# A change to a kernel

A Trainium2 kernel in raw Bass. Each change is traced through the code before it is run; then its result is given, and at the end why.

## The inputs

From the reference program:

~~~python
D_MODEL = 1024
BATCH = 1
SEQ = 1024
DEPTH = 2
DEC_BATCH = 8
DEC_SEQ = 8
PAST_LEN = 2048
PAGE_SIZE = 128
N_A_LAYERS = DEPTH // 2
N_B_LAYERS = DEPTH - N_A_LAYERS
A_HEADS = 8
A_DQK = D_MODEL // 16
A_DV = D_MODEL // A_HEADS
A_CHUNK = 64
A_F_BIAS_LO = 3.0
A_F_BIAS_HI = 6.0
B_HEADS = 8
B_D_NOPE = 128
B_D_ROPE = 64
B_D_V = 128
B_KV_RANK = D_MODEL // 4
B_Q_RANK = D_MODEL // 2
Q_BLOCK = 128
ROPE_THETA = 10000.0
ATTN_SCALE = (B_D_NOPE + B_D_ROPE) ** -0.5
N_EXPERTS = 16
N_GROUPS = 4
EXPERTS_PER_GROUP = N_EXPERTS // N_GROUPS
TOP_K = 2
D_EXPERT = D_MODEL // 2
MOE_BLOCK = 128
ALPHA = (2 * DEPTH) ** 0.25
BETA = (8 * DEPTH) ** -0.25
EPS = 1e-6
kernel_name = 'yoco_mlstm_mla_grouped_moe_decoder_step'
f32 = jnp.float32
~~~

The reference program's inputs, by name, type and shape:

~~~text
x_prompt: float32 [1, 1024, 1024]
x_sample: float32 [8, 8, 1024]
cache_latent: float32 [160, 128, 256]
cache_krope: float32 [160, 128, 64]
page_table: int32 [8, 16]
state_C: float32 [1, 8, 8, 64, 128]
state_n: float32 [1, 8, 8, 64]
state_m: float32 [1, 8, 8]
c_prompt: float32 [1, 1024]
c_sample: float32 [8, 1024]
ada_w: float32 [2, 1024, 6144]
ada_b: float32 [2, 6144]
ln_g: float32 [2, 2, 1024]
ln_b: float32 [2, 2, 1024]
a_w_in: float32 [1, 1024, 3088]
a_b_gates: float32 [1, 16]
a_norm_g: float32 [1, 1024]
a_w_out: float32 [1, 1024, 1024]
b_w_kv_a: float32 [1024, 320]
b_kv_norm_g: float32 [256]
b_w_uk: float32 [256, 8, 128]
b_w_uv: float32 [256, 8, 128]
b_w_dq: float32 [1, 1024, 512]
b_q_norm_g: float32 [1, 512]
b_w_uq: float32 [1, 512, 1536]
b_w_o: float32 [1, 1024, 1024]
router_w: float32 [1024, 16]
router_b: float32 [16]
e_w_gate: float32 [2, 16, 1024, 512]
e_w_up: float32 [2, 16, 1024, 512]
e_w_down: float32 [2, 16, 512, 1024]
~~~

## The kernel

This version passes the check below. Parts that the changes do not touch are left out, as marked.

~~~python
from contextlib import ExitStack
import math
import numpy as np
import concourse.bass as bass
from concourse import mybir
F32 = mybir.dt.float32
F32R = mybir.dt.float32r
I32 = mybir.dt.int32
ALU = mybir.AluOpType
ACT = mybir.ActivationFunctionType
AX = mybir.AxisListType.X
P = 128
D = 1024
KD = D // P
HALF = 512
SEQ = 1024
BATCHES, STEPS = 8, 8
NSAMP = BATCHES * STEPS
N = SEQ + NSAMP
PT = SEQ // P
# ... lines 21 to 35 left out
FE = 512
FT = FE // P
ROWS = P // 2
SLOTS = E + (2 * N - 3 * (ROWS + 1)) // P
# ... lines 40 to 51 left out
    at = (layer * 6 + which) * D
# ... lines 53 to 59 left out
    for _ in range(n):
# ... lines 61 to 66 left out
        def sb(n, s, d=F32):
            return ctx.enter_context(nc.sbuf_tensor(f"in_{n}", s, d))
        def sem(n):
            return nc.alloc_semaphore(f"in_{n}")
        mods_at = -(-nc.sbuf_base // 32) * 32
        room, moved = sb("gate_room", [P, 4 * D]), sb("moved", [P, D])
        hh = sb("h_upper", [P, KD, SEQ], F32R)
        hx = nc.alloc_sbuf_tensor_at("in_h", [P, KD, SEQ], F32, offset=nc.sbuf_base)
        hl = sb("h_lower", [P, KD, SEQ], F32R)
        hxS = nc.alloc_sbuf_tensor_at("in_h_sample", [P, KD, 2 * NSAMP], F32, offset=nc.sbuf_base)
        hS = sb("h_sample_halves", [P, KD, 2 * NSAMP], F32R)
        raw = sb("w_raw", [P, 2, HALF])
        halves_at = nc.sbuf_base
        wh, wl = sb("w_upper", [P, 2, KD, HALF], F32R), sb("w_lower", [P, 2, KD, HALF], F32R)
# ... lines 81 to 94 left out
        s_gw, s_gh, s_T, s_xT, s_h, s_hh, s_hl, s_hi, s_lo, s_mm, s_ev, s_gm, s_ge, s_gt, s_gc = (sem(x) for x in (
            "gate_weights_loaded", "gate_upper", "x_turned", "xT_copied", "hT_ready", "hT_upper", "hT_lower", "w_upper",
            "w_lower", "tile_summed", "tile_out", "gates_summed", "gates_out", "gates_turned", "gates_copied"))
        s_zero, s_id, s_tri, s_const = (sem(x) for x in ("zeroed", "ident_loaded", "tri_loaded", "constants_loaded"))
        s_x = [sem(f"x_loaded{j}") for j in range(5)]
# ... lines 100 to 102 left out
        s_st = [sem("stored_even"), sem("stored_odd"), sem("stored_sample")]
        s_c, s_exp, s_silu = sem("c_loaded"), sem("c_exp"), sem("silu_ready")
# ... lines 105 to 112 left out
        s_args, s_exps, s_dd, s_back, s_gst = (sem(x) for x in (
            "exp_args", "exps_ready", "decay_diag", "turned_back", "gates_stored"))
        CS, NC = STEPS, PT + BATCHES
        at = [g.x_at + 6 * D * 4, mods_at]
# ... lines 117 to 244 left out
        def lower(v, c, i, par):
            v.wait_ge(s_hi, KD * c + i * 2 + par + 1)
            at = (slice(None), c % 2, bass.ds(i * 2 + par, 1), slice(None))
            nc.vector.tensor_tensor(wl[at].rearrange("p o n -> p (o n)"), raw[:, par, :],
                                    wh[at].rearrange("p o n -> p (o n)").bitcast(F32), ALU.subtract).then_inc(s_lo, 1)
# ... lines 250 to 727 left out
def stage_mlstm(nc, g):
    ORDER = (0, PT) + tuple(range(1, PT))
    LAST = len(ORDER) - 1
    S = ORDER.index(PT)
    with nc.cleanup_on_exit(), ExitStack() as ctx:
        def sb(n, s, d=F32):
            return ctx.enter_context(nc.sbuf_tensor(f"m_{n}", s, d))
        def sem(n):
            return nc.alloc_semaphore(f"m_{n}")
# ... lines 737 to 763 left out
        wh, wl = ([g.o_w[k][:, z, :] for k in range(KD)] for z in range(2))
# ... lines 765 to 780 left out
        s_cs, s_st, s_dec = sem("state_loaded"), sem("states_stored"), sem("state_decayed")
# ... lines 782 to 784 left out
        s_ng, s_side, s_hi, s_lo, s_mh, s_ml, s_out = (sem(x) for x in (
            "out_norm_loaded", "out_side_loaded", "out_w_upper", "out_w_lower", "mix_upper", "mix_lower", "tile_projected"))
# ... lines 787 to 807 left out
        def head_at(h, rows=slice(0, P)):
# ... lines 809 to 1356 left out
def stage_out_proj(nc, g, layer, weight, x_prompt, x_sample):
    with nc.cleanup_on_exit(), ExitStack() as ctx:
        def sb(n, s, d=F32):
            return ctx.enter_context(nc.sbuf_tensor(f"o{layer}_{n}", s, d))
        def sem(n):
            return nc.alloc_semaphore(f"o{layer}_{n}")
# ... lines 1363 to 1370 left out
        raw = sb("w_raw", [P, 2, D])
# ... lines 1372 to 1379 left out
        psR = ctx.enter_context(nc.psum_tensor(f"o{layer}_psR", [P, HALF], F32))
# ... lines 1381 to 1390 left out
            mix_halves, gate = [sb(f"mix_halves{z}", [P, 2, KD, P], F32R) for z in range(2)], sb("gate", [P, D])
# ... lines 1392 to 1394 left out
        READ = 1 if EARLY else 0
        wh, wl = ([halves[k][:, z, :] for k in range(KD)] for z in range(2))
# ... lines 1397 to 1399 left out
        s_hi, s_lo, s_ld, s_gate, s_rw, s_mh, s_ml, s_Y, s_read, s_mean, s_sd, s_h2, s_T, s_hT, s_R, s_done = (
            sem(x) for x in ("w_upper", "w_lower", "side_loaded", "gate_loaded", "router_loaded", "mix_upper",
                             "mix_lower", "y_summed", "y_read", "mean_ready", "deviation", "h2_ready", "h2_turned", "h2T_ready",
                             "logits_summed", "logits_out"))
# ... lines 1404 to 1406 left out
        s_st = [sem("h2_stored0"), sem("h2_stored1")]
# ... lines 1408 to 1411 left out
        FILL = 4
        @block.sync
        def _(sp):
# ... lines 1415 to 1442 left out
            for t in range(TILES):
# ... lines 1444 to 1447 left out
                if layer == 0 and first < PLACES:
                    more = min(FILL, PLACES - first) * P
# ... lines 1450 to 1455 left out
        def _(pe):
            T = nc.tensor
            def project(t, ks):
# ... lines 1459 to 1464 left out
                for k in ks:
                    if t == 0:
                        pe.wait_ge(s_lo, k + 1)
                    up, lw = mh[par][:, k, 0:n], ml[par][:, k, 0:n]
# ... lines 1469 to 1595 left out
        def _(v):
# ... lines 1597 to 1611 left out
            def lower(t):
                n, par = rows_of(t), t % 2
                v.wait_ge(s_mh, t + 1 - SPLIT)
                V.tensor_tensor(ml[par][:, :, 0:n], g.mixT[:, :, t * P:t * P + n], mh[par][:, :, 0:n].bitcast(F32),
                                ALU.subtract).then_inc(s_ml, 1)
# ... lines 1617 to 1685 left out
def stage_experts(nc, g, layer):
    with nc.cleanup_on_exit(), ExitStack() as ctx:
        def sb(n, s, d=F32):
            return ctx.enter_context(nc.sbuf_tensor(f"e{layer}_{n}", s, d))
        def sem(n):
            return nc.alloc_semaphore(f"e{layer}_{n}")
        UNIT = KD * FE
# ... lines 1693 to 1717 stand in the diff
        s_used = [sem(f"weights_used{z}") for z in range(3)]
        s_tok, s_ask, s_x, s_xt, s_xh, s_xl, s_xu = (sem(n) for n in (
            "tokens_ready", "rows_asked", "rows_gathered", "rows_turned", "xT_upper", "xT_lower", "xT_half_used"))
        s_silu, s_hid, s_ht, s_hh, s_hl, s_out, s_st, s_end = (sem(n) for n in (
            "silu_ready", "hidden_ready", "hidden_turned", "hT_upper", "hT_lower", "y_out", "y_stored", "passed"))
# ... lines 1723 to 1729 stand in the diff
            "hT_copied", "y_out", "y_stored"))
        block = ctx.enter_context(nc.Block())
        GATE, UP, DOWN = range(3)
        at = [routing_at]
        def scratch(n, shape, d=F32):
            t = nc.alloc_sbuf_tensor_at(f"e{layer}_{n}", shape, d, offset=at[0])
# ... lines 1736 to 1739 left out
        sc, sel, work = scratch("scores", sh3), scratch("sel", sh3), scratch("work", sh3)
# ... lines 1741 to 1745 left out
        both, place = scratch("both", [P, TILES + 1, E], F32R), scratch("place", sh3)
        before, every = scratch("before", [P, P], F32R), scratch("every", [P, P], F32R)
        more, least = scratch("more", [P, E, TILES]), scratch("least", [P, E, TILES])
# ... lines 1749 to 1756 left out
        slotf, restf = scratch("slot_float", [P, TABLE]), scratch("rests", [P, TABLE])
        assert at[0] <= routing_at + 2 * UNIT * 4
# ... lines 1759 to 1770 stand in the diff
                                     partf[:, 1, k * TILES + lo:k * TILES + hi].unsqueeze(2).broadcast_to(shape),
                                     ALU.is_equal)
        def slots(eng, body):
            used = table(eng, g.slots_used, 0)
            with eng.Fori(0, SLOTS - 1) as b:
                with eng.If(used > b + 1):
                    body(b)
                with eng.Else():
                    eng.sem_inc(s_end, 1)
        @block.sync
# ... lines 1781 to 1792 stand in the diff
            sp.dma_start(rb[:], g.router_b.broadcast_to([P, E])).then_inc(s_ld, 16)
            sp.dma_start(counts[:], g.const["counts"]).then_inc(s_ld, 16)
# ... lines 1795 to 1825 stand in the diff
                                         g.mods[0:1, (6 + SHIFT1) * D:(7 + SHIFT1) * D])):
# ... lines 1827 to 1833 left out
        def _(po):
            def gather(rows):
                nc.gpsimd.indirect_dma_start(xg[:], None, g.h2, bass.IndirectOffsetOnAxis(rows, axis=0)
                                             ).then_inc(s_x, 16)
# ... lines 1838 to 1840 left out
            def take(column, j):
                nc.gpsimd.tensor_copy(tok[:, j:j + 1], tokens[:, bass.ds(column, 1)])
                po.drain()
            def gather_rest(b, h):
                take(h + (SLOTS - 1), 1)
                po.wait_ge(s_xt, b + 1)
                po.sem_inc(s_end, 1)
# ... lines 1848 to 1869 stand in the diff
            def turn_x(b):
                pe.wait_ge(s_x, 16 * b + 16)
                for k in range(KD):
                    mm = T.transpose(psX[:, k, :], xg[:, k * P:(k + 1) * P], g.ident[:])
                mm.then_inc(s_xt, 1)
            def piece(out, upper, lower, z, c, n, w):
# ... lines 1876 to 1882 left out
            def rows(k):
                return slice(k * FE, (k + 1) * FE)
            def gate(b, half):
                pe.wait_ge(s_xl, b * 2 + half + 1)
                for c in (2 * half, 2 * half + 1):
                    pe.wait_ge(s_lo[GATE], b * PIECES + PIECES + c + 1)
                    mm = piece(psG[:, 0, :], xh, xl, GATE, c, KD // PIECES, rows)
                if half:
                    mm.then_inc(s_used[GATE], 1)
            def up(b):
                pe.wait_ge(s_hid, b + 1)
                for c in range(PIECES):
                    pe.wait_ge(s_lo[UP], b * PIECES + PIECES + c + 1)
                    mm = piece(psG[:, 1, :], xh, xl, UP, c, KD // PIECES, rows)
# ... lines 1897 to 1903 stand in the diff
                pe.sem_inc(s_end, 1)
# ... lines 1905 to 1931 stand in the diff
                for f in range(FT):
                    mm = T.transpose(psH[:, f, :], hid[:, f * P:(f + 1) * P], g.ident[:])
                mm.then_inc(s_ht, 1)
            def down(b, pieces=range(PIECES)):
                pe.wait_ge(s_hl, b + 1)
                pe.wait_ge(s_out, b + 1)
                for c in pieces:
                    pe.wait_ge(s_lo[DOWN], b * PIECES + PIECES + c + 1)
                    for y2 in range(2):
                        mm = piece(psY[:, y2, :], hh, hl, DOWN, c, 1,
# ... lines 1942 to 1974 stand in the diff
            T.matmul(psY[:, 0, 0:(TILES + 1) * E], before[:], b2, start=True, stop=False)
# ... lines 1976 to 1980 left out
            for j, (k, lo, hi) in enumerate(((0, 0, TILES), (1, 0, 5), (1, 5, TILES))):
                pe.wait_ge(s_row, j + 1)
                for t in range(lo, hi):
                    mm = T.matmul(psH[:, 0, 0:PLACES], hot_row[:, k, t, :], hot_slot[:, k, t, :],
# ... lines 1985 to 1987 left out
            turn_x(0)
            keep_warm(T, g, psG[:, 1, 0:P], 3)
# ... lines 1990 to 2009 stand in the diff
            def copy_x(half):
                S.copy(xh[:, half * 4:half * 4 + 4, :], psX[:, half * 4:half * 4 + 4, :]).then_inc(s_xh, 1)
            def silu(b):
                act.wait_ge(s_used[GATE], b + 1)
                S.activation(hid[:], psG[:, 0, :], ACT.Silu).then_inc(s_silu, 1)
            def copy_hidden(b):
                act.wait_ge(s_ht, b + 1)
                S.copy(hh[:], psH[:]).then_inc(s_hh, 1)
            def store(b):
                act.wait_ge(s_used[DOWN], b + 2)
                act.wait_ge(s_st, 16 * b + 32)
                for z in range(2):
                    S.copy(y[:, z * HALF:(z + 1) * HALF], psY[:, z, :])
                act.drain()
# ... lines 2024 to 2085 stand in the diff
            S.copy(before[:], g.tri[:, 2, :])
# ... lines 2087 to 2089 left out
            upper(GATE, 0)
            upper(UP, 0)
            act.wait_ge(s_xt, 1)
            copy_x(0)
            copy_x(1)
# ... lines 2095 to 2100 stand in the diff
                    slot(b)
# ... lines 2102 to 2123 stand in the diff
        def _(v):
            V = nc.vector
            def lower(z, b, pieces=range(PIECES)):
# ... lines 2127 to 2133 stand in the diff
                at = (slice(None), slice(half * 4, half * 4 + 4), slice(None))
                V.tensor_tensor(xl[at], psX[at], xh[at].bitcast(F32), ALU.subtract).then_inc(s_xl, 1)
            def multiply(b):
                v.wait_ge(s_silu, b + 1)
                v.wait_ge(s_used[UP], b + 1)
                V.tensor_tensor(hid[:], hid[:], psG[:, 1, :], ALU.mult).then_inc(s_hid, 1)
            def lower_hidden(b):
                v.wait_ge(s_hh, b + 1)
# ... lines 2142 to 2173 stand in the diff
                down = g.count_down[:, E - n:E].unsqueeze(1).broadcast_to([P, TILES, n])
# ... lines 2175 to 2178 left out
                V.tensor_tensor(hot, hot, down, ALU.mult)
# ... lines 2180 to 2184 left out
            def tables_of_counts():
                up = g.count_up[:, 0:E]
# ... lines 2187 to 2237 left out
            def count():
# ... lines 2239 to 2318 left out
            V.tensor_scalar(tokens[:], psH[:, 0, 0:PLACES], float(N), None, ALU.add).then_inc(s_tok, 1)
            lower(GATE, 0, range(3))
            lower_x(0, 0)
            lower_x(0, 1)
            lower(GATE, 0, range(3, PIECES))
            weigh()
            v.drain()
            lower(UP, 0)
            slots(v, slot)
# ... lines 2328 to 2338 stand in the diff
            return ctx.enter_context(nc.sbuf_tensor(f"c{layer}_{n}", s, d))
        def sem(n):
            return nc.alloc_semaphore(f"c{layer}_{n}")
# ... lines 2342 to 2345 left out
        lg, lbS, gate = sb("lg", [P, D]), sb("lb_sample", [NSAMP, D]), sb("gate", [P, 2, D])
        lb33, both_rows, ones = sb("lb33", [P, D]), sb("lb_rows", [P, D], F32R), sb("ones_copy", [P, P], F32R)
        ya, yb = sb("ya", [P, RING, D]), sb("yb", [P, RING, D])
        psN = ctx.enter_context(nc.psum_tensor(f"c{layer}_psN", [P, 2, D], F32))
        s_zero, s_lb, s_lg, s_lbS, s_gate, s_gateS, s_row, s_low = (sem(x) for x in (
            "rows_zeroed", "lb_loaded", "lg_loaded", "lb_sample_loaded", "gate_loaded", "gate_sample_loaded",
            "lb_upper", "lb_lower"))
# ... lines 2353 to 2364 stand in the diff
            sp.wait_ge(s_g[0], 32)
            sp.dma_start(lg[:], g.ln_g[r:r + 1, :].broadcast_to([P, D])).then_inc(s_lg, 16)
            sp.wait_ge(s_cen, 1)
            load_mods(sp, g, gate[:, 1, :], layer, GATE2, True, s_gateS)
            sp.dma_start(lbS[:], g.ln_b[r:r + 1, :].broadcast_to([NSAMP, D])).then_inc(s_lbS, 16)
            if last:
                for t in range(PT):
                    sp.wait_ge(s_x, t + 1)
                    sp.dma_start(g.y_prompt[t * P:(t + 1) * P, :], g.x[:, t, :]).then_inc(s_st, 16)
                sp.wait_ge(s_x, TILES)
                sp.dma_start(g.y_sample, g.x[0:NSAMP, PT, :]).then_inc(s_st, 16)
                sp.wait_ge(s_st, 16 * TILES)
# ... lines 2377 to 2404 left out
        def _(act):
            S = nc.scalar
            def first(t):
# ... lines 2408 to 2443 left out
        def _(v):
# ... lines 2445 to 2449 left out
            def both(t):
                n, r = rows_of(t), t % RING
                z = zr[0:n, r, :]
                v.wait_ge(s_first, t + 1)
                V.scalar_tensor_tensor(out=z, in0=yb[0:n, r, :], scalar=g.weight[0:n, 1, t:t + 1], in1=z,
                                       op0=ALU.mult, op1=ALU.add).then_inc(s_both, 1)
            def gated(t):
# ... lines 2457 to 2461 left out
                v.drain()
# ... lines 2463 to 2468 stand in the diff
                v.drain()
# ... lines 2470 to 2505 left out
def stage_combine_latents(nc, g):
# ... lines 2507 to 2509 left out
    with nc.cleanup_on_exit(), ExitStack() as ctx:
        def sb(n, s, d=F32):
            return ctx.enter_context(nc.sbuf_tensor(f"l_{n}", s, d))
        def sem(n):
            return nc.alloc_semaphore(f"l_{n}")
        raw, rows, gate = g.l_raw, g.l_rows, g.l_gate
# ... lines 2516 to 2534 left out
        xh, xl = sb("x_upper", [P, KD, P], F32R), sb("x_lower", [P, KD, P], F32R)
# ... lines 2536 to 2555 left out
        s_T, s_xh, s_xl, s_mm, s_ss, s_ms, s_root, s_nrm, s_post, s_out, s_cql, s_hT, s_hTc = (sem(x) for x in (
            "turned", "x_upper", "x_lower", "projected", "squares_summed", "mean_squares", "roots", "normalised",
# ... lines 2558 to 2563 stand in the diff
            sp.wait_ge(s_g[0], 32)
# ... lines 2565 to 2570 stand in the diff
            sp.dma_start(lb[0:NSAMP, :], g.ln_b[1:2, :].broadcast_to([NSAMP, D])).then_inc(s_ln, 16)
# ... lines 2572 to 2575 left out
            def store(i):
                t, n, par = i, rows_of(i), i % 2
                sp.wait_ge(s_nrm, i + 1)
                sp.dma_start(g.lat[t * P:t * P + n, :], lat[0:n, par, :]).then_inc(s_st[par], 16)
                sp.dma_start(g.krope[t * P:t * P + n, :], kr[0:n, par, 0, :]).then_inc(s_st[par], 16)
# ... lines 2581 to 2696 left out
        def _(act):
# ... lines 2698 to 2707 left out
            def first(i):
# ... lines 2709 to 2791 left out
        def _(v):
# ... lines 2793 to 2808 left out
            def lower(k):
                v.wait_ge(s_up, k + 1)
                v.wait_ge(s_braw, k + 1)
                V.scalar_tensor_tensor(out=wlk[:, k, :], in0=raw[:, k, 0:KVA], scalar=feat[:, 0, k:k + 1],
                                       in1=whk[:, k, :].bitcast(F32), op0=ALU.mult, op1=ALU.subtract)
                V.scalar_tensor_tensor(out=wlq[:, k, :], in0=raw[:, k, KVA:], scalar=gain[:, k:k + 1],
                                       in1=whq[:, k, :].bitcast(F32), op0=ALU.mult, op1=ALU.subtract)
                v.drain()
                v.sem_inc(s_low, 1)
            def gated(i):
# ... lines 2819 to 2828 left out
                V.tensor_tensor(z, z, (gateS if t == PT else gate)[0:n, :], ALU.mult).then_inc(s_gated, 1)
                v.drain()
# ... lines 2831 to 2836 stand in the diff
# ... lines 2837 to 2842 left out
            def offset(i):
# ... lines 2844 to 2849 left out
            def lower_x(i, z):
                n = rows_of(i)
                v.wait_ge(s_xh, 2 * i + z + 1)
                V.tensor_tensor(xl[:, 4 * z:4 * z + 4, 0:n], psT[:, 4 * z:4 * z + 4, 0:n],
                                xh[:, 4 * z:4 * z + 4, 0:n].bitcast(F32), ALU.subtract).then_inc(s_xl, 1)
# ... lines 2855 to 2941 left out
def stage_attend(nc, g):
# ... lines 2943 to 2946 left out
    with nc.cleanup_on_exit(), ExitStack() as ctx:
        def sb(n, s, d=F32):
            return ctx.enter_context(nc.sbuf_tensor(f"a_{n}", s, d))
        def sem(n):
            return nc.alloc_semaphore(f"a_{n}")
# ... lines 2952 to 2971 left out
        xh = g.mixT[:, H - 2, 0:D].rearrange("p (a n) -> p a n", a=2)
# ... lines 2973 to 2976 left out
        psS = ctx.enter_context(nc.psum_tensor("a_psS", [P, 5, HALF], F32))
# ... lines 2978 to 2998 left out
        def rows(z):
# ... lines 3000 to 3016 left out
        def halves(par2, t, i):
# ... lines 3018 to 3439 left out
        def _(v):
            V = nc.vector
            def lower(pair, par2):
                v.wait_ge(s_wh, pair * 2 + par2 + 1)
                V.tensor_tensor(wnl[:], wn[:], wnh[:].bitcast(F32), ALU.subtract).then_inc(s_wl, 1)
                if not par2:
                    v.wait_ge(s_wrh, pair + 1)
                    V.tensor_tensor(wrl[:], wr[:], wrh[:].bitcast(F32), ALU.subtract).then_inc(s_wrl, 1)
# ... lines 3448 to 3458 left out
            def head(pair, par2, more=True):
                h = pair * 2 + par2
                kind = list(tiles(par2))
                def maximum(t, i, c):
# ... lines 3463 to 3465 left out
                    if i is None:
# ... lines 3467 to 3475 left out
                        else:
                            last = nmS[:, (c - 1) % 2:(c - 1) % 2 + 1]
# ... lines 3478 to 3620 left out
def constants():
# ... lines 3622 to 3626 left out
    row, here = 16 * (s // 32) + s % 32, s % 32 < 16
# ... lines 3628 to 3652 left out
def build(nc, ins, const, outs, stages=99):
# ... lines 3654 to 3693 left out
    ctx = ExitStack()
    with ctx:
        def dram(n, s, d=F32):
            return nc.dram_tensor(n, s, d, kind="Internal").ap()
        def sb(n, s, d=F32):
            return ctx.enter_context(nc.sbuf_tensor(n, s, d))
        g.mods = dram("mods", [9, 12 * D])
        g.qkvo = dram("qkvo", [N, A_IN])
        g.MD = dram("M_by_chunk", [TILES, H, P])
# ... lines 3703 to 3708 stand in the diff
        g.x = sb("x", [P, TILES, D])
        g.ones = sb("ones", [P, P])
        g.resident = {}
        for k in RESIDENT:
            shape, _ = CONST_SHAPES[k]
            if k == "tri":
                g.tri_at = -(-nc.sbuf_base // 32) * 32
            g.resident[k] = sb(f"c_{k}", list(shape))
        g.ident = g.resident["ident"]
# ... lines 3718 to 3729 left out
        g.slot_halves = sb("slot_halves", [P, TABLE], I32)
        g.slots_used = sb("slots_used", [P, 1], I32)
        with ExitStack() as gated:
            def gsb(n, s):
                return gated.enter_context(nc.sbuf_tensor(n, s, F32))
            g.gates = gsb("gates", [P, TILES, GATES])
# ... lines 3736 to 3745 left out
            g.o_mix = [nc.alloc_sbuf_tensor_at(f"o0_mix_halves{z}", [P, 2, KD, P], F32R,
                                               offset=top - (3 + z) * unit - D * 4) for z in range(2)]
# ... lines 3748 to 3770 left out
        with nc.sbuf_tensor("mixT1", [P, KD, N], F32) as g.mixT:
            with ExitStack() as attending:
                def asb(n, s):
                    return attending.enter_context(nc.sbuf_tensor(n, s, F32))
# ... lines 3775 to 3792 left out
def kernel(**inputs):
# ... lines 3794 to 3799 left out
    table = constants()
# ... lines 3801 to 3818 left out
~~~

## The check

Each version is built for the chip and then run in the instruction-level simulator with its race detector on. The run must end, and the outputs must be finite and agree with the reference within bounds. A version can fail by a data race, a semaphore race, a deadlock, NaN or inf, wrong values, a read of memory that it has not written, or a refusal by the build. The simulator fills memory that was never written with NaN and refuses most reads of bytes that still belong to an earlier tile.

## Change 1, to the kernel above

~~~diff
--- before.py
+++ after.py
@@ -1693,25 +1693,29 @@
         PIECES = 4
         PC = UNIT // PIECES
         raw_at = -(-nc.sbuf_base // 32) * 32
-        raw = sb("raw", [P, 3, UNIT])
+        raw_gate_up = sb("raw_gate_up", [P, 2, UNIT])
+        sb("aligning", [P, -nc.sbuf_base % 256 // 4])
+        xh, xl = sb("xh", [P, KD, P], F32R), sb("xl", [P, KD, P], F32R)
+        hh, hl = sb("hh", [P, FT, P], F32R), sb("hl", [P, FT, P], F32R)
+        hid = sb("hid", [P, FE])
+        raw_down = sb("raw_down", [P, UNIT])
+        raw = [raw_gate_up[:, 0, :], raw_gate_up[:, 1, :], raw_down[:]]
         wh = sb("wh", [P, 3, UNIT], F32R)
         routing_at = nc.sbuf_base + UNIT * 4
         wl = sb("wl", [P, 3, UNIT], F32R)
         tokens = nc.alloc_sbuf_tensor_at(f"e{layer}_tokens", [P, PLACES], I32, offset=g.tri_at + 3 * P * 4)
         tok = sb("tok", [P, 2], I32)
         xg = sb("xg", [P, D])
-        xh, xl = sb("xh", [P, KD, P], F32R), sb("xl", [P, KD, P], F32R)
-        hid = sb("hid", [P, FE])
-        hh, hl = sb("hh", [P, FT, P], F32R), sb("hl", [P, FT, P], F32R)
         y = sb("y", [P, D])
-        xf = [sb("x_half_low", [P, KD // 2, ROWS]),
-              nc.alloc_sbuf_tensor_at(f"e{layer}_x_half_high", [P, KD // 2, ROWS], F32, offset=g.tri_at)]
-        hf = xf[0][:].rearrange("p k t -> p (k t)").rearrange("p (j c) -> p j c", j=2)
+        parked = g.x[:, PT, :]
+        xr = parked[:, 0:KD * ROWS].rearrange("p (k t) -> p k t", k=KD)
+        hidr, hr = parked[:, HALF:HALF + FE // 2], parked[:, HALF + FE // 2:D]
+        yr = [nc.alloc_sbuf_tensor_at(f"e{layer}_y_rest", [P, FE // 2], F32, offset=g.tri_at), hr]
         psX = ctx.enter_context(nc.psum_tensor(f"e{layer}_psX", [P, KD, P], F32))
         psG = ctx.enter_context(nc.psum_tensor(f"e{layer}_psG", [P, 2, FE], F32))
         psH = ctx.enter_context(nc.psum_tensor(f"e{layer}_psH", [P, FT, P], F32))
         psY = ctx.enter_context(nc.psum_tensor(f"e{layer}_psY", [P, 2, HALF], F32))
-        psS = ctx.enter_context(nc.psum_tensor(f"e{layer}_psS", [P, 2, FE // 2], F32))
+        psR = ctx.enter_context(nc.psum_tensor(f"e{layer}_psR", [P, 2, FE // 2], F32))
         s_raw = [sem(f"weights_loaded{z}") for z in range(3)]
         s_hi = [sem(f"upper_parts{z}") for z in range(3)]
         s_lo = [sem(f"lower_parts{z}") for z in range(3)]
@@ -1723,7 +1727,7 @@
         s_ld, s_e, s_oh, s_cnt, s_num, s_tab = (sem(x) for x in (
             "side_loaded", "exp_ready", "choices", "counted", "tokens_summed", "tables_ready"))
         s_low_tri, s_slot, s_row = (sem(x) for x in ("triangle_ready", "slots_ready", "rows_ready"))
-        s_split = sem("weights_all_split")
+        s_split, s_parked = sem("weights_all_split"), sem("x_parked")
         s_rest = [sem(f"raw_weights_used{z}") for z in range(3)]
         s_rx, s_rt, s_rxf, s_rsilu, s_rhid, s_rht, s_rhf, s_rout, s_rst = (sem(f"rest_{n}") for n in (
             "rows_gathered", "rows_turned", "xT_copied", "silu_ready", "hidden_ready", "hidden_turned",
@@ -1759,12 +1763,13 @@
         def table(eng, t, at):
             least, most = (0, E - 1) if t is g.slot_expert else (1, E + 1) if t is g.slot_halves else (E, SLOTS)
             return eng.value_load(t[0:1, bass.ds(at, 1)], min_val=least, max_val=most)
-        def either(eng, b, whole, both):
-            here, after = (table(eng, g.slot_halves, b + j) for j in range(2))
-            with eng.If(after > here):
-                both(here)
+        def rests(eng, b, n):
+            return [table(eng, g.slot_halves, b + j) for j in range(n + 1)]
+        def with_rest(eng, count, next_count, work):
+            with eng.If(next_count > count):
+                work(count)
             with eng.Else():
-                whole()
+                eng.sem_inc(s_end, 1)
         def hot_rows(v, k, lo, hi):
             shape = [P, hi - lo, P]
             return v.tensor_tensor(hot_row[:, k, lo:hi, :], counts[:, 0:P].unsqueeze(1).broadcast_to(shape),
@@ -1781,12 +1786,12 @@
         def _(sp):
             def fetch(z, e):
                 src = (g.e_gate, g.e_up, g.e_down)[z]
-                sp.dma_start(raw[:, z, :].rearrange("p (k f) -> p k f", k=KD if z < 2 else FT),
+                sp.dma_start(raw[z].rearrange("p (k f) -> p k f", k=KD if z < 2 else FT),
                              src[bass.ds(e, 1)].rearrange("o (k p) f -> p (o k) f", p=P)).then_inc(s_raw[z], 16)
             def load(z, b):
                 e = table(sp, g.slot_expert, b) + layer * E
-                halves = table(sp, g.slot_halves, b)
-                sp.wait_ge(s_rest[z], halves)
+                count = table(sp, g.slot_halves, b)
+                sp.wait_ge(s_rest[z], count)
                 sp.sem_inc(s_end, 1)
                 sp.wait_ge(s_lo[z], b * PIECES + PIECES)
                 fetch(z, e)
@@ -1795,31 +1800,25 @@
             for z in range(3):
                 fetch(z, layer * E)
                 sp.sem_inc(s_rest[z], 1)
+            sp.dma_start(g.x_parked, parked[0:NSAMP, :]).then_inc(s_parked, 16)
             sp.wait_ge(s_tab, 1)
             load(GATE, 1)
             load(UP, 1)
-            def slot(b):
-                def gate_first():
-                    load(GATE, b + 1)
-                    load(DOWN, b)
-                def down_first(_):
-                    load(DOWN, b)
-                    load(GATE, b + 1)
-                either(sp, b, gate_first, down_first)
-                load(UP, b + 1)
             used = table(sp, g.slots_used, 0)
             with sp.Fori(1, SLOTS - 1) as b:
                 with sp.If(used > b + 1):
-                    slot(b)
+                    load(GATE, b + 1)
+                    load(DOWN, b)
+                    load(UP, b + 1)
                 with sp.Else():
                     sp.sem_inc(s_end, 1)
             load(DOWN, used - 1)
             if layer == 0:
                 assert raw_at == g.mix_at and g.l_spare_at <= g.mix_at + 2 * UNIT * 4
                 sp.wait_ge(s_split, 1)
-                halves = table(sp, g.slot_halves, used)
+                count = table(sp, g.slot_halves, used)
                 for z in (GATE, UP):
-                    sp.wait_ge(s_rest[z], halves)
+                    sp.wait_ge(s_rest[z], count)
                     sp.sem_inc(s_end, 1)
                 for j, src in enumerate((g.ln_g[1:2, :], g.ln_b[1:2, :],
                                          g.mods[0:1, (6 + SCALE1) * D:(7 + SCALE1) * D],
@@ -1848,22 +1847,17 @@
                 nc.gpsimd.indirect_dma_start(xg[0:ROWS, :], None, g.h2, bass.IndirectOffsetOnAxis(tok[0:ROWS, 1:2], axis=0)
                                              ).then_inc(s_rx, 16)
             def slot(b):
+                mine, after = rests(po, b + 1, 1)
                 po.wait_ge(s_x, 16 * b + 16)
                 take(b + 1, 0)
-                def whole():
-                    po.wait_ge(s_xt, b + 1)
-                def both(h):
-                    gather_rest(b, h)
-                    po.wait_ge(s_rt, h)
-                either(po, b, whole, both)
+                po.wait_ge(s_xt, b + 1)
+                po.sem_inc(s_ask, 1)
+                po.wait_ge(s_rt, mine)
                 po.sem_inc(s_ask, 1)
                 gather(tok[:, 0:1])
+                with_rest(po, mine, after, lambda h: gather_rest(b + 1, h))
+            with_rest(po, *rests(po, 0, 1), lambda h: gather_rest(0, h))
             slots(po, slot)
-            last = table(po, g.slots_used, 0) - 1
-            def none():
-                po.sem_inc(s_end, 1)
-            po.wait_ge(s_x, 16 * last + 16)
-            either(po, last, none, lambda h: gather_rest(last, h))
         @block.tensor
         def _(pe):
             T = nc.tensor
@@ -1897,7 +1891,7 @@
                     if c == 1:
                         mm.then_inc(s_xu, 1)
                 mm.then_inc(s_used[UP], 1)
-            def column_groups(n):
+            def sides(n):
                 return [slice(z * n, z * n + n) for z in range(2)]
             def turn_rest(h):
                 pe.wait_ge(s_rx, 16 * h)
@@ -1905,27 +1899,35 @@
                 for k in range(KD):
                     mm = T.transpose(psX[:, k, 0:ROWS], xg[0:ROWS, k * P:(k + 1) * P], g.ident[0:ROWS, 0:ROWS])
                 mm.then_inc(s_rt, 1)
-            def gate_up_rest(h):
-                pe.wait_ge(s_rxf, 2 * h)
+            def rest_product(z):
+                for k in range(KD):
+                    for r, c in zip(sides(ROWS), sides(FE // 2)):
+                        mm = T.matmul(psR[r, z, :], xr[:, k, :], raw[z][:, k * FE + c.start:k * FE + c.stop],
+                                      start=(k == 0), stop=(k == KD - 1))
+                mm.then_inc(s_rest[z], 1)
+            def gate_rest(h, stored):
+                pe.wait_ge(s_rout, stored)
+                pe.sem_inc(s_end, 1)
+                pe.wait_ge(s_rxf, h)
+                rest_product(GATE)
+            def up_rest(h):
                 pe.wait_ge(s_rout, h)
-                for z in (GATE, UP):
-                    for k in range(KD):
-                        for r, c in zip(column_groups(ROWS), column_groups(FE // 2)):
-                            mm = T.matmul(psS[r, z, :], xf[k // 4][:, k % 4, :],
-                                          raw[:, z, k * FE + c.start:k * FE + c.stop], start=(k == 0), stop=(k == KD - 1))
-                    mm.then_inc(s_rest[z], 1)
+                rest_product(UP)
             def turn_rest_hidden(h):
                 pe.wait_ge(s_rhid, h)
                 for j in range(2):
-                    mm = T.transpose(psH[:, j, :], hid[:, j * P:(j + 1) * P], g.ident[:])
+                    mm = T.transpose(psR[:, 1, j * P:(j + 1) * P], hidr[:, j * P:(j + 1) * P], g.ident[:])
                 mm.then_inc(s_rht, 1)
-            def down_rest(h):
+            def down_rest(h, gates):
+                pe.wait_ge(s_rsilu, gates)
+                pe.sem_inc(s_end, 1)
                 pe.wait_ge(s_rhf, h)
-                out = psS[:].rearrange("p z f -> p (z f)")
+                out = psR[:].rearrange("p z f -> p (z f)")
                 for f in range(FT):
-                    for r, c in zip(column_groups(ROWS), column_groups(HALF)):
-                        mm = T.matmul(out[r, :], hf[:, f % 2, column_groups(ROWS)[f // 2]],
-                                      raw[:, DOWN, f * D + c.start:f * D + c.stop], start=(f == 0), stop=(f == FT - 1))
+                    at = f % 2 * P + f // 2 * ROWS
+                    for r, c in zip(sides(ROWS), sides(HALF)):
+                        mm = T.matmul(out[r, :], hr[:, at:at + ROWS], raw[DOWN][:, f * D + c.start:f * D + c.stop],
+                                      start=(f == 0), stop=(f == FT - 1))
                 mm.then_inc(s_rest[DOWN], 1)
             def turn_hidden(b):
                 pe.wait_ge(s_hid, b + 2)
@@ -1942,33 +1944,24 @@
                                    lambda k: slice(k * D + y2 * HALF, k * D + (y2 + 1) * HALF))
                 if pieces[-1] == PIECES - 1:
                     mm.then_inc(s_used[DOWN], 1)
-            def with_rest(b, h, more=True):
-                turn_rest(h)
+            def slot(b):
+                here, soon, later = rests(pe, b, 2)
+                pe.wait_ge(s_xl, b * 2 + 2)
+                turn_x(b + 1)
                 up(b)
-                gate_up_rest(h)
+                with_rest(pe, here, soon, up_rest)
+                pe.wait_ge(s_silu, b + 1)
+                gate(b + 1, 0)
                 turn_hidden(b)
-                if more:
-                    turn_x(b + 1)
+                with_rest(pe, here, soon, turn_rest_hidden)
+                gate(b + 1, 1)
+                with_rest(pe, soon, later, turn_rest)
                 down(b, range(2))
-                turn_rest_hidden(h)
+                with_rest(pe, soon, later, lambda h: gate_rest(h, here))
                 down(b, range(2, PIECES))
-                down_rest(h)
-                if more:
-                    pe.wait_ge(s_silu, b + 1)
-                    gate(b + 1, 0)
-                    gate(b + 1, 1)
-            def slot(b):
-                pe.wait_ge(s_xl, b * 2 + 2)
-                def whole():
-                    turn_x(b + 1)
-                    up(b)
-                    pe.wait_ge(s_silu, b + 1)
-                    gate(b + 1, 0)
-                    turn_hidden(b)
-                    gate(b + 1, 1)
-                    down(b)
-                either(pe, b, whole, lambda h: with_rest(b, h))
+                with_rest(pe, here, soon, lambda h: down_rest(h, later - 1))
             pe.sem_inc(s_used[DOWN], 1)
+            pe.sem_inc(s_rt, 1)
             pe.wait_ge(s_oh, 1)
             pe.wait_ge(s_low_tri, 1)
             b2 = both[:].rearrange("p t e -> p (t e)")
@@ -1990,20 +1983,25 @@
             gate(0, 0)
             gate(0, 1)
             pe.wait_ge(s_tab, 1)
+            first = rests(pe, 0, 1)
+            with_rest(pe, *first, turn_rest)
+            with_rest(pe, *first, lambda h: gate_rest(h, h))
             slots(pe, slot)
             last = table(pe, g.slots_used, 0) - 1
-            def whole():
-                up(last)
-                turn_hidden(last)
-                down(last)
-            either(pe, last, whole, lambda h: with_rest(last, h, False))
+            here, soon, later = rests(pe, last, 2)
+            up(last)
+            with_rest(pe, here, soon, up_rest)
+            turn_hidden(last)
+            with_rest(pe, here, soon, turn_rest_hidden)
+            down(last)
+            with_rest(pe, here, soon, lambda h: down_rest(h, later - 1))
         @block.scalar
         def _(act):
             S = nc.scalar
             def upper(z, b, pieces=range(PIECES)):
                 act.wait_ge(s_raw[z], b * 16 + 16)
                 for c in pieces:
-                    S.copy(wh[:, z, c * PC:(c + 1) * PC], raw[:, z, c * PC:(c + 1) * PC]).then_inc(s_hi[z], 1)
+                    S.copy(wh[:, z, c * PC:(c + 1) * PC], raw[z][:, c * PC:(c + 1) * PC]).then_inc(s_hi[z], 1)
             def renew(z, b, used, pieces=range(PIECES)):
                 act.wait_ge(s_used[z], used)
                 upper(z, b, pieces)
@@ -2024,62 +2022,51 @@
                 act.sem_inc(s_out, 1)
                 act.dma_start(g.yrows[bass.ds(b * P, P), :], y[:]).then_inc(s_st, 16)
             def copy_rest(h):
-                act.wait_ge(s_rt, h)
-                for j in range(2):
-                    S.copy(xf[j][:], psX[:, 4 * j:4 * j + 4, 0:ROWS]).then_inc(s_rxf, 1)
+                act.wait_ge(s_rt, h + 1)
+                S.copy(xr, psX[:, :, 0:ROWS]).then_inc(s_rxf, 1)
             def silu_rest(h):
                 act.wait_ge(s_rest[GATE], h + 1)
-                S.activation(hid[:, 0:FE // 2], psS[:, 0, :], ACT.Silu).then_inc(s_rsilu, 1)
+                S.activation(hidr, psR[:, 0, :], ACT.Silu).then_inc(s_rsilu, 1)
             def copy_rest_hidden(h):
+                act.wait_ge(s_rst, 64 * h)
+                act.sem_inc(s_end, 1)
                 act.wait_ge(s_rht, h)
-                S.copy(hf, psH[:, 0:2, :]).then_inc(s_rhf, 1)
-            def store_rest(b, h, rows):
+                S.copy(hr, psR[:, 1, :]).then_inc(s_rhf, 1)
+            def store_rest(h):
                 act.wait_ge(s_rest[DOWN], h + 1)
-                act.wait_ge(s_st, 16 * b + 32)
-                S.copy(rows[:, 0:HALF], psS[:].rearrange("p z f -> p (z f)"))
+                for j in range(2):
+                    S.copy(yr[j][:, :], psR[:, j, :])
                 act.drain()
                 act.sem_inc(s_rout, 1)
                 for z in range(2):
-                    act.dma_start(g.yrows[bass.ds((h + (SLOTS - 1)) * P, ROWS), z * HALF:(z + 1) * HALF],
-                                  rows[z * ROWS:(z + 1) * ROWS, 0:HALF]).then_inc(s_rst, 16)
+                    for j in range(2):
+                        at = z * HALF + j * (HALF // 2)
+                        act.dma_start(g.yrows[bass.ds((h + (SLOTS - 1)) * P, ROWS), at:at + HALF // 2],
+                                      yr[j][z * ROWS:(z + 1) * ROWS, :]).then_inc(s_rst, 16)
             def slot(b, first=False):
-                def whole():
-                    renew(GATE, b + 1, b + 1)
-                    if not first:
-                        store(b - 1)
-                    act.wait_ge(s_xt, b + 2)
-                    act.wait_ge(s_xu, b + 1)
-                    copy_x(0)
-                    renew(DOWN, b, b + 1, range(2))
-                    act.wait_ge(s_used[UP], b + 1)
-                    copy_x(1)
-                    renew(DOWN, b, b + 1, range(2, PIECES))
-                    copy_hidden(b)
-                    renew(UP, b + 1, b + 1, range(2))
-                    silu(b + 1)
-                    renew(UP, b + 1, b + 1, range(2, PIECES))
-                def both(h):
-                    copy_rest(h)
-                    if not first:
-                        store(b - 1)
-                    renew(DOWN, b, b + 1)
-                    copy_hidden(b)
-                    silu_rest(h)
-                    act.wait_ge(s_xt, b + 2)
-                    act.wait_ge(s_used[UP], b + 1)
-                    copy_x(0)
-                    copy_x(1)
-                    copy_rest_hidden(h)
-                    renew(GATE, b + 1, b + 1)
-                    store_rest(b, h, y)
-                    renew(UP, b + 1, b + 1, range(2))
-                    act.wait_ge(s_rst, 32 * h)
-                    silu(b + 1)
-                    renew(UP, b + 1, b + 1, range(2, PIECES))
-                either(act, b, whole, both)
+                here, soon, later = rests(act, b, 2)
+                renew(GATE, b + 1, b + 1)
+                if not first:
+                    store(b - 1)
+                act.wait_ge(s_xt, b + 2)
+                act.wait_ge(s_xu, b + 1)
+                copy_x(0)
+                renew(DOWN, b, b + 1, range(2))
+                act.wait_ge(s_used[UP], b + 1)
+                copy_x(1)
+                renew(DOWN, b, b + 1, range(2, PIECES))
+                copy_hidden(b)
+                with_rest(act, here, soon, copy_rest_hidden)
+                renew(UP, b + 1, b + 1, range(2))
+                silu(b + 1)
+                with_rest(act, soon, later, copy_rest)
+                renew(UP, b + 1, b + 1, range(2, PIECES))
+                with_rest(act, soon, later, silu_rest)
+                with_rest(act, here, soon, store_rest)
             act.sem_inc(s_st, 32)
             act.sem_inc(s_out, 1)
             act.sem_inc(s_rout, 1)
+            act.sem_inc(s_rst, 64)
             for z in range(3):
                 act.sem_inc(s_hi[z], PIECES)
             S.activation(sc[:], g.logits[:], ACT.Exp, scale=-1.0).then_inc(s_e, 1)
@@ -2095,6 +2082,10 @@
             silu(0)
             act.wait_ge(s_tab, 1)
             used = table(act, g.slots_used, 0)
+            act.wait_ge(s_parked, 16)
+            nearest = rests(act, 0, 1)
+            with_rest(act, *nearest, copy_rest)
+            with_rest(act, *nearest, silu_rest)
             slot(0, True)
             with act.Fori(1, SLOTS - 1) as b:
                 with act.If(used > b + 1):
@@ -2102,22 +2093,15 @@
                 with act.Else():
                     act.sem_inc(s_end, 1)
             last = used - 1
-            def whole():
-                store(used - 2)
-                renew(DOWN, last, last + 1)
-                copy_hidden(last)
-            def both(h):
-                copy_rest(h)
-                store(used - 2)
-                renew(DOWN, last, last + 1)
-                copy_hidden(last)
-                silu_rest(h)
-                copy_rest_hidden(h)
-                store_rest(last, h, xg)
-                act.wait_ge(s_rst, 32 * h)
-                act.sem_inc(s_end, 1)
-            either(act, last, whole, both)
+            here, soon = rests(act, last, 1)
+            store(used - 2)
+            renew(DOWN, last, last + 1)
+            copy_hidden(last)
+            with_rest(act, here, soon, copy_rest_hidden)
             store(last)
+            with_rest(act, here, soon, store_rest)
+            act.wait_ge(s_rst, soon * 64)
+            act.sem_inc(s_end, 1)
             act.wait_ge(s_st, used * 16 + 32)
             act.sem_inc(s_end, 1)
         @block.vector
@@ -2127,7 +2111,7 @@
                 for c in pieces:
                     v.wait_ge(s_hi[z], b * PIECES + PIECES + c + 1)
                     at = slice(c * PC, (c + 1) * PC)
-                    V.tensor_tensor(wl[:, z, at], raw[:, z, at], wh[:, z, at].bitcast(F32), ALU.subtract
+                    V.tensor_tensor(wl[:, z, at], raw[z][:, at], wh[:, z, at].bitcast(F32), ALU.subtract
                                     ).then_inc(s_lo[z], 1)
             def lower_x(b, half):
                 v.wait_ge(s_xh, b * 2 + half + 1)
@@ -2142,32 +2126,21 @@
                 V.tensor_tensor(hl[:], psH[:], hh[:].bitcast(F32), ALU.subtract).then_inc(s_hl, 1)
             def multiply_rest(h):
                 v.wait_ge(s_rsilu, h)
+                v.sem_inc(s_end, 1)
                 v.wait_ge(s_rest[UP], h + 1)
-                V.tensor_tensor(hid[:, 0:FE // 2], hid[:, 0:FE // 2], psS[:, 1, :], ALU.mult).then_inc(s_rhid, 1)
-            def with_rest(b, h):
+                V.tensor_tensor(hidr, hidr, psR[:, 1, :], ALU.mult).then_inc(s_rhid, 1)
+            def slot(b):
+                here, soon = rests(v, b, 1)
+                lower(GATE, b + 1)
+                lower_x(b + 1, 0)
+                lower(DOWN, b, range(1))
                 multiply(b)
-                lower(DOWN, b, range(3))
+                lower_x(b + 1, 1)
+                lower(DOWN, b, range(1, 3))
+                with_rest(v, here, soon, multiply_rest)
                 lower_hidden(b)
                 lower(DOWN, b, range(3, PIECES))
-                multiply_rest(h)
-            def slot(b):
-                def whole():
-                    lower(GATE, b + 1)
-                    lower_x(b + 1, 0)
-                    lower(DOWN, b, range(1))
-                    multiply(b)
-                    lower_x(b + 1, 1)
-                    lower(DOWN, b, range(1, 3))
-                    lower_hidden(b)
-                    lower(DOWN, b, range(3, PIECES))
-                    lower(UP, b + 1)
-                def both(h):
-                    with_rest(b, h)
-                    lower_x(b + 1, 0)
-                    lower_x(b + 1, 1)
-                    lower(GATE, b + 1)
-                    lower(UP, b + 1)
-                either(v, b, whole, both)
+                lower(UP, b + 1)
             def wide(a, n=E):
                 return a.unsqueeze(2).broadcast_to([P, TILES, n])
             def first_largest(values, hot, n):
@@ -2328,11 +2301,11 @@
             v.drain()
             v.sem_inc(s_split, 1)
             last = table(v, g.slots_used, 0) - 1
-            def whole():
-                lower(DOWN, last)
-                multiply(last)
-                lower_hidden(last)
-            either(v, last, whole, lambda h: with_rest(last, h))
+            here, soon = rests(v, last, 1)
+            lower(DOWN, last)
+            multiply(last)
+            with_rest(v, here, soon, multiply_rest)
+            lower_hidden(last)
 def stage_combine(nc, g, layer, last):
     with nc.cleanup_on_exit(), ExitStack() as ctx:
         def sb(n, s, d=F32):
@@ -2353,12 +2326,14 @@
         s_first, s_both, s_mean, s_ss, s_dev, s_cen, s_rec, s_diag, s_mm, s_x, s_st = (sem(x) for x in (
             "first_weighted", "both_summed", "mean_ready", "squares_summed", "deviation", "centred", "reciprocal",
             "diagonal_ready", "scaled", "x_ready", "y_stored"))
+        s_back = sem("x_sample_back")
         s_g = [sem(f"rows_gathered{r}") for r in range(RING)]
         block = ctx.enter_context(nc.Block())
         @block.sync
         def _(sp):
             r = 2 * layer + 1
             load_mods(sp, g, gate[:, 0, :], layer, GATE2, False, s_gate)
+            sp.dma_start(g.x[0:NSAMP, PT, :], g.x_parked).then_inc(s_back, 16)
             sp.wait_ge(s_zero, 1)
             sp.dma_start(lb33[0:1, :], g.ln_b[r:r + 1, :]).then_inc(s_lb, 16)
             sp.dma_start(lb33[32:33, :], g.ln_b[r:r + 1, :]).then_inc(s_lb, 16)
@@ -2463,6 +2438,8 @@
                 V.tensor_tensor(z, z, gate[0:n, t // PT, :], ALU.mult)
             def residual(t):
                 n, par, z = rows_of(t), t % 2, zr[0:rows_of(t), t % RING, :]
+                if t == PT:
+                    v.wait_ge(s_back, 16)
                 v.drain()
                 V.scalar_tensor_tensor(out=z, in0=g.x[0:n, t, :], scalar=ALPHA, in1=z, op0=ALU.mult, op1=ALU.add,
                                        accum_out=total[0:n, par:par + 1])
@@ -2558,6 +2535,7 @@
             "latents_turned", "latents_out", "cq_lower", "h_turned", "h_copied"))
         s_st = [sem("rows_stored0"), sem("rows_stored1")]
         s_kept = [sem("x_kept0"), sem("x_kept1")]
+        s_back = sem("x_sample_back")
         block = ctx.enter_context(nc.Block())
         @block.sync
         def _(sp):
@@ -2565,6 +2543,7 @@
             sp.dma_start(gkv[:], g.kv_norm_g.broadcast_to([P, KVR])).then_inc(s_side, 16)
             sp.dma_start(gq[:], g.q_norm_g.broadcast_to([P, QR])).then_inc(s_side, 16)
             sp.dma_start(trig[:], g.const["trig_tok"]).then_inc(s_side, 16)
+            sp.dma_start(g.x[0:NSAMP, PT, :], g.x_parked).then_inc(s_back, 16)
             load_mods(sp, g, gateS, 0, GATE2, True, s_gateS)
             load_mods(sp, g, scale, 1, SCALE1, True, s_mods)
             sp.dma_start(lg[0:NSAMP, :], g.ln_g[1:2, :].broadcast_to([NSAMP, D])).then_inc(s_ln, 16)
@@ -2831,6 +2810,8 @@
             def middle(i):
                 t, n, par = i, rows_of(i), i % 2
                 z = g.x[0:n, t, :]
+                if t == PT:
+                    v.wait_ge(s_back, 16)
                 V.scalar_tensor_tensor(out=z, in0=z, scalar=ALPHA, in1=y[0:n, par, 0, :], op0=ALU.mult, op1=ALU.add)
                 v.drain()
                 v.sem_inc(s_mid, 1)
@@ -3703,6 +3684,7 @@
         g.interD = dram("inter_by_chunk", [TILES, H, P])
         g.h2 = dram("h2", [N + 1, D])
         g.yrows = dram("yrows", [PLACES * P, D])
+        g.x_parked = dram("x_parked", [NSAMP, D])
         g.x_kept = dram("x_kept", [N, D])
         g.x_done = dram("x_done", [N, D])
         g.x_at = -(-nc.sbuf_base // 32) * 32
~~~

### Trace

1. Hunks in order.
- Buffers: `raw` splits into `raw_gate_up` and `raw_down`. `xh, xl, hh, hl, hid` move between them, after an `aligning` filler. `xf`/`hf` give way to `xr`, `hidr`, `hr` inside `g.x[:, PT, :]`, plus `y_rest` at `g.tri_at`. `psS` becomes `psR`. `s_parked` is new.
- Helpers: `either` becomes `rests`/`with_rest`.
- SP: parks x in DRAM; one load order, GATE b+1, DOWN b, UP b+1.
- Pool: the rest of slot b+1 is gathered in slot b.
- PE: the rest is cut into `turn_rest`, in `psX`, and `gate_rest`, `up_rest`, `turn_rest_hidden`, `down_rest`, all in `psR`; `s_rt` starts at 1.
- ACT and DVE: matching pieces; `s_rst` starts at 64 and gains 64 per rest.
- Both combine stages: restore x and wait on `s_back` at t == PT. `g.x_parked` is a new DRAM tensor.

2. Space and operands. psX 2 banks, psG 2, psH 1, psY 2, psR 1: 8 banks. SBUF loses `x_half_low` (1024 B) and gains at most 252 B. `xr` is 8·64 = 512 columns, `hidr` 512..768, `hr` 768..1024, all disjoint. `y_rest` covers 1024 B at `tri_at`; `tri[:, 2, :]` starts at 1024 and `tokens` at 1536, so neither overlaps. `multiply_rest` has one PSUM input. `psR[64:128, ...]` starts at a legal column tile. Could `-nc.sbuf_base % 256 // 4` be 0, giving an empty tensor? The base is set in unprinted lines, so this stays open.

3. Does parking lose x? SP copies `parked[0:NSAMP, :]` to DRAM. ACT runs `act.wait_ge(s_parked, 16)` before the first `copy_rest`, the first write there; `hidr` and `hr` come later on ACT, and DVE follows `s_rsilu`. The combine stages read back after the block, and DVE waits `s_back` directly before the printed use of `g.x[0:n, PT]`. Only rows 0..63 are used, and these are the rows restored.

4. Counts for the first rest, h = 1. Pool's `gather_rest(0, 1)` waits `s_xt` 1, then `s_rx` reaches 16. `turn_rest(1)` waits 16 and takes `s_rt` from 1 to 2. `copy_rest` waits h+1 = 2. `gate_rest(1, 1)` waits `s_rout` 1 (initial) and `s_rxf` 1, and takes `s_rest[GATE]` from 1 to 2. `silu_rest` waits 2. `multiply_rest` waits `s_rsilu` 1 and `s_rest[UP]` 2. `copy_rest_hidden` waits `s_rst` 64, the initial value. After four DMAs it is 128 = 64·2, what h = 2 waits for. The final `soon * 64` is the initial 64 plus 64 per rest. The counts agree.

5. Is xg overwritten early? In slot b Pool waits `s_xt` b+1 and `s_rt` ≥ halves[b+1], which with the initial 1 means every rest up to slot b is turned; then it gathers b+1. `gather_rest(b+1)` waits `s_xt` b+2, so PE has seen that gather and read it. `tok[:, 1:2]` is rewritten only after the earlier rest was turned, which required its `s_rx`.

6. psX. `turn_rest(soon)` follows `gate(b+1, 1)`, which waits `s_xl` for both halves, so `copy_x` and `lower_x` have read psX. The next `turn_x` follows `gate_rest(soon)` with `s_rxf`, so `copy_rest` has read. `xr` is rewritten after `s_rt`, and `up_rest(here)` is an earlier matmul on PE; the Trainium skill's TensorE page says matmuls complete in program order.

7. psR with rests in consecutive slots (here = 1, soon = 2, later = 3). `up_rest(1)` writes z=1; DVE multiplies; `turn_rest_hidden(1)` waits `s_rhid` and rewrites z=1; ACT copies it to `hr`. Does `gate_rest(2)` hit an unread z=0? `silu_rest(1)` precedes `multiply_rest(1)`, already waited for through `s_rhid`. `down_rest(1, 2)` overwrites z=0, but waits `s_rsilu` 2, so `silu_rest(2)` has read it, and `s_rhf` 1 covers `copy_rest_hidden`. `store_rest(1)` follows; `up_rest(2)` waits `s_rout` 2. The start flag clears bits only, and every earlier group in the bank is complete by then.
If slot b+1 has no rest, later = soon = 2 and the wait is `s_rsilu` 1, already met.

8. Can two engines be in psR's bank together? `gate_rest(2)` waits `s_rxf`, and `copy_rest` follows `copy_rest_hidden` on ACT, so that pair is ordered. `up_rest(h)` after a slot without a rest needs only an old `s_rout`; ACT may still be in `silu_rest(h)` reading z=0 while PE writes z=1. The bytes are disjoint, but the PSUM page of the Trainium skill calls the same bank and quadrant a collision. No printed line orders that pair. The removed `gate_up_rest` overlapped the same way: UP matmuls followed GATE's increment at once while ACT read `psS[:, 0, :]`, and that version passed. This is evidence about the check, not a guarantee; the risk stays small.

9. `hr` and `yr`. `store_rest` writes `hr` after `s_rest[DOWN]` h+1, so `down_rest` has read it. The next `copy_rest_hidden` waits 64·h, so all four DMAs have landed. DMA columns are z·512 + j·256, matching `psR[z*64.., j, :]`. `at = f % 2 * P + f // 2 * ROWS` equals the old `hf[:, f % 2, ...]`.

10. Deadlock. Middle trip b:
- SP: `load(GATE, b+1)` needs slot b's gate rest (PE slot b−1); `load(DOWN, b)` needs slot b−1's down rest; `load(UP, b+1)` needs slot b's up rest (early in PE slot b).
- PE: `turn_rest_hidden` needs `multiply_rest`, which needs `lower_x(b+1, 1)` and DOWN pieces 1–2; ACT supplies the last of these after `s_used[UP]`, already given.
- ACT: `copy_rest_hidden` needs that transpose; `silu(b+1)` needs `gate(b+1, 1)`, next on PE; `copy_rest(soon)` needs `turn_rest`, next after; `silu_rest(soon)` needs `gate_rest`, which needs `down(b, 0..1)`, hence `s_hl`, and DVE reaches `lower_hidden` without a later ACT piece.
- `store_rest(here)` comes last on ACT and `down_rest` last on PE.
No cycle. For trip 0, `load(UP, 1)` blocks SP until `up_rest(1)`, which needs only work already loaded.

11. Last slot. Gate and gather for `last` ran in slot last−1. ACT stores last−1, copies hidden, then the rest. DVE's `multiply_rest` precedes `lower_hidden`, as PE's `turn_rest_hidden` precedes `down`. `down_rest` waits `later - 1` with later = halves[used+1]. Is that index inside `TABLE`? With SLOTS = 31 the static maximum is 30+2 = 32; `TABLE` and the table's fill are not printed. A cumulative count would repeat the total there and the wait would be met. This remains open.

12. Layer 0 prefetch. SP waits `s_split` and both `s_rest` counts before reusing the gate/up raw area; the retained assertion bounds it by `raw_at + 2*UNIT*4`, which is exactly `raw_gate_up`.

13. Weighing. The riskiest new access is `gate_rest(soon)` and `down_rest(here)` sharing psR, closed by `pe.wait_ge(s_rsilu, gates)` and `s_rhf`. What remains open is the unprinted table width, the filler width and the bank overlap of step 8. No printed line leads to a failure, so the forecast is a pass.

Verdict before the run: it passes the check (chance of passing: 75 in 100).

### Result

The version failed with a data race.

~~~text
PsumBankConflict: PSUM bank conflict (core 0): PE WRITE(e0_psR) and the earlier Activation READ(e0_psR) both use PSUM bank 7, partitions 0-31, and nothing orders them: the earlier instruction is Activation instruction #426 and engine PE is only synchronized with Activation instructions through #425.
Prior Instruction I-7523 : ACT Activation wait:S[e0_raw_weights_used0]>=R[Activation_tmp_7520] out=[dt.float32@x_set+8704:[[9216, 128], [1, 256]]] in=[dt.float32@e0_psR_set:[[512, 128], [1, 256]], 0, 1, 0] func=ActivationFunctionType.Silu  update:S[e0_rest_silu_ready]++1
Current Instruction I-7106 :  PE Matmult wait:S[e0_rest_y_out]>=R[PE_tmp_load_slot_halves_7007] out=[dt.float32@e0_psR_set+256:[[512, 64], [1, 256]]] in=[dt.float32@e0_raw_gate_up_set+4096:[[8192, 128], [1, 256]], dt.float32@x_set+8192:[[9216, 128], [1, 64]]] start_tensor_calc=True stop_tensor_calc=False tile_size=(128, 64) tile_position=(0, 0) 
~~~

## Trying a fix

Step 8 found this pair. Activation I-7523 (#426), Silu, reads e0_psR in bank 7; PE I-7106, start of `up_rest`, waits only `e0_rest_y_out` and knows Activation through #425. `up_rest` must also wait for `s_rsilu` h, with `s_rout` kept for the earlier store.

~~~diff
--- before.py
+++ after.py
@@ -1913,4 +1913,6 @@
             def up_rest(h):
                 pe.wait_ge(s_rout, h)
+                pe.sem_inc(s_end, 1)
+                pe.wait_ge(s_rsilu, h)
                 rest_product(UP)
             def turn_rest_hidden(h):
~~~

`silu_rest(h)` raises `s_rsilu` to h, so the UP products follow its read in every slot, the last included. No cycle forms: that Silu needs `gate_rest(h)`, earlier on PE, and no later PE work. The other PE writes to psR are ordered after its readers by `s_rhid`, `s_rxf`, `s_rhf`, `s_rout` and the wait of `down_rest` on `s_rsilu`. What remains is a second fault hidden behind the first, in the restored x rows, the filler or the table's end; the pass stays likelier. Chance of passing: 80 in 100.

The patched version ran through, but was refused by a rule of the check.

~~~text
negative_wait: it waits on a semaphore against a negative constant, or a register that may be negative, for which a chip waits for ever: leave such a wait out: ['PE_tmp_16192', 'PE_tmp_16371', 'PE_tmp_7260', 'PE_tmp_7439']
~~~

### A second try, on top of the first

The run shows that the first fault is gone: the kernel ran through, and no bank conflict is reported. A rule on wait values that it hid now shows. All four named registers are PE's, two numbered near 7260 and two near 16192, likely two per layer. The two printed PE waits with a subtraction are `down_rest(h, later - 1)`, in `slot` and after the last slot. `table` bounds `later` below by 1, so the difference can only reach 0, but the derived register is likely not credited with that bound. A repair must wait without subtracting. Starting `s_rsilu` at 1, as `s_rout` and `s_rt` start, makes that wait `later`; `up_rest` and `multiply_rest` then wait h + 1. The order stays the same, whereas dropping the wait would reopen the bank overlap.

~~~diff
--- before.py
+++ after.py
@@ -1914,5 +1914,5 @@
                 pe.wait_ge(s_rout, h)
                 pe.sem_inc(s_end, 1)
-                pe.wait_ge(s_rsilu, h)
+                pe.wait_ge(s_rsilu, h + 1)
                 rest_product(UP)
             def turn_rest_hidden(h):
@@ -1962,5 +1962,5 @@
                 with_rest(pe, soon, later, lambda h: gate_rest(h, here))
                 down(b, range(2, PIECES))
-                with_rest(pe, here, soon, lambda h: down_rest(h, later - 1))
+                with_rest(pe, here, soon, lambda h: down_rest(h, later))
             pe.sem_inc(s_used[DOWN], 1)
             pe.sem_inc(s_rt, 1)
@@ -1997,5 +1997,5 @@
             with_rest(pe, here, soon, turn_rest_hidden)
             down(last)
-            with_rest(pe, here, soon, lambda h: down_rest(h, later - 1))
+            with_rest(pe, here, soon, lambda h: down_rest(h, later))
         @block.scalar
         def _(act):
@@ -2070,4 +2070,5 @@
             act.sem_inc(s_rout, 1)
             act.sem_inc(s_rst, 64)
+            act.sem_inc(s_rsilu, 1)
             for z in range(3):
                 act.sem_inc(s_hi[z], PIECES)
@@ -2128,5 +2129,5 @@
                 V.tensor_tensor(hl[:], psH[:], hh[:].bitcast(F32), ALU.subtract).then_inc(s_hl, 1)
             def multiply_rest(h):
-                v.wait_ge(s_rsilu, h)
+                v.wait_ge(s_rsilu, h + 1)
                 v.sem_inc(s_end, 1)
                 v.wait_ge(s_rest[UP], h + 1)
~~~

Every wait on `s_rsilu` rises by one together with its start, so each still means the same Silu. For here = 1, `later` is 2 or 3, and the count is 2 after the first Silu and 3 after the second. No derived register on these waits comes from a subtraction. The initial increment sits on ACT, which makes all the others. The residual risk is that the named registers belong to another wait, such as one built from `last`. Chance of passing: 88 in 100.

The patched version passed the check.

The run confirms both mendings together, in the simulator only: the patched version was not run on a chip. The first patch cures the bank overlap and gives up the overlap of `up_rest`'s products with the Silu. Seeding `s_rsilu` removes the subtraction and keeps the order. "The two printed PE waits with a subtraction" is too narrow: `up(last)` and `down(last)` also wait on values built from `last = table(pe, g.slots_used, 0) - 1`. Tying the four registers to `later - 1` was an inference, which the pass supports.

## Why change 1 failed

The deciding rule is in the PSUM page of the Trainium skill: two engines may not access one bank and quadrant at once, whichever columns they touch. Both halves of `psR` are 256 fp32 columns, so together they fill one 2 KiB bank.

Before the change an indirect wait kept the pair apart. ACT ran `copy_hidden(b)` before `silu_rest(h)`, and PE gave its `s_ht` in `turn_hidden(b)`, after both products of `gate_up_rest(h)`.

In the new code `s_rout` covers only what ACT did up to an earlier `store_rest`. For the first rest, or after a slot without one, nothing before `up_rest(h)` covered the Silu; with rests in consecutive slots, the earlier slot's `down_rest` did.

The second rule is the check's: a wait value must not come from a register that may be negative, since a chip would wait for ever on a negative one. Seeding the semaphore avoids the subtraction. Here `table` bounds `later` below by 1, so `later - 1` could not be negative: this part of the patch keeps the same order and only satisfies the check, while the added wait in `up_rest` removes the fault that a chip could meet.

A chip would be harmed if the two accesses overlap: the same page reports an error status and mostly wrong data for colliding readers (not run).

The trace in hindsight. Step 8 found the very pair and quoted the bank rule, then dismissed it: "The removed `gate_up_rest` overlapped the same way". That was not checked against where the removed code stood. It did issue the UP matmuls directly after GATE's increment, but ACT reached `silu_rest(h)` only after `copy_hidden(b)`, which needed PE's later `turn_hidden(b)`. The change removed that protection, since `silu_rest(soon)` now precedes slot b+1's `turn_hidden`.

Step 7 asked about `gate_rest(2)` only by the bytes of z=0. By bank, the `s_rxf` chain named in step 8 orders it after `copy_rest_hidden(here)`, and that chain holds, because `copy_rest(soon)` follows it on ACT. Steps 7 and 11 checked that the wait for `later - 1` would be met, but not whether its register would be accepted; the second run refused four such PE registers, and the patched version passes without that subtraction.

Step 13 named a closed pair as riskiest, and its "No printed line leads to a failure" was false: the printed lines of step 8 were enough for one.

To carry over. When a rewrite moves PSUM readers and writers that share one bank and quadrant, find for each cross-engine pair the wait that orders it, disjoint columns included; before trusting the old code's overlap, look for an indirect wait there, such as one through `copy_hidden`. Where a wait would count one less than a loaded register, start the semaphore one higher instead of subtracting.
